# A change to a kernel

A Trainium2 kernel in raw Bass. Each change is traced through the code before it is run; then its result is given, and at the end why.

## The inputs

From the reference program:

~~~python
D_MODEL = 1024
BATCH = 1
SEQ = 1024
DEPTH = 2
CHUNK = 64
Q_BLOCK = 128
N_MIXERS = 2
N_DIFF_LAYERS = (DEPTH + N_MIXERS - 1) // N_MIXERS
N_MLA_LAYERS = DEPTH // N_MIXERS
DA_HEAD_DIM = 64
DA_HEADS = D_MODEL // (2 * DA_HEAD_DIM)
MLA_HEADS = 16
MLA_NOPE = 64
MLA_ROPE = 32
MLA_V = 64
MLA_Q_LORA = 512
MLA_KV_LORA = 256
ROPE_THETA = 10000.0
REL_BUCKETS = 32
REL_MAX_DIST = 128
D_FF = 4 * D_MODEL
DEEPNORM_ALPHA = (2 * DEPTH) ** 0.25
DEEPNORM_BETA = (8 * DEPTH) ** -0.25
LN_EPS = 1e-5
RMS_EPS = 1e-6
kernel_name = 'hybrid_diffattn_mla_deepnorm_adaln_encoder'
F32 = jnp.float32
~~~

The reference program's inputs, by name, type and shape:

~~~text
x: float32 [1, 1024, 1024]
c: float32 [1, 1024]
pos_offset: int32 [1]
ada_w: float32 [2, 1024, 6144]
ada_b: float32 [2, 6144]
ln_g: float32 [2, 2, 1024]
ln_b: float32 [2, 2, 1024]
rel_table: float32 [32, 8]
da_w_qkv: float32 [1, 1024, 3072]
da_w_o: float32 [1, 1024, 1024]
da_lam_q1: float32 [1, 64]
da_lam_k1: float32 [1, 64]
da_lam_q2: float32 [1, 64]
da_lam_k2: float32 [1, 64]
da_subln_w: float32 [1, 128]
mla_w_down: float32 [1, 1024, 800]
mla_q_norm_w: float32 [1, 512]
mla_w_uq: float32 [1, 512, 1536]
mla_kv_norm_w: float32 [1, 256]
mla_w_ukv: float32 [1, 256, 2048]
mla_w_o: float32 [1, 1024, 1024]
ffn_w1: float32 [2, 1024, 4096]
ffn_w2: float32 [2, 4096, 1024]
~~~

## The kernel

This version passes the check below. Parts that the changes do not touch are left out, as marked.

~~~python
import math
from contextlib import ExitStack
import concourse.bass as bass
from concourse import mybir
F32 = mybir.dt.float32
F32R = mybir.dt.float32r
I32 = mybir.dt.int32
ALU = mybir.AluOpType
ACT = mybir.ActivationFunctionType
P = 128
D = 1024
S = 1024
KT = D // P
HALF = 512
NH = S // HALF
NQ = S // P
DEPTH = 2
D_FF = 4 * D
CHUNK = 64
HEADS0 = 8
HD = 64
HEADS1 = 16
NOPE, ROPE, VD = 64, 32, 64
Q_LORA, KV_LORA = 512, 256
QT, KVT = Q_LORA // P, KV_LORA // P
REL_BUCKETS, REL_MAX_DIST = 32, 128
ALPHA = (2 * DEPTH) ** 0.25
LN_EPS, RMS_EPS = 1e-5, 1e-6
LAM_INIT = 0.8 - 0.6 * math.exp(-0.3 * 0)
# ... lines 30 to 32 left out
BW = 512
# ... lines 34 to 70 left out
def rel_ranges():
    nb, exact = REL_BUCKETS // 2, REL_BUCKETS // 4
    def bucket(rel):
# ... lines 74 to 79 left out
        return n + (nb if rel > 0 else 0)
    runs, start = [], -(S - 1)
    for r in range(-(S - 1), P + 1):
# ... lines 83 to 86 left out
def encoder(nc, x, c, pos_offset, ada_w, ada_b, ln_g, ln_b, rel_table, w_qkv, w_o0, lq1, lk1, lq2,
            lk2, subln_w, w_down, q_norm_w, w_uq, kv_norm_w, w_ukv, w_o1, ffn_w1, ffn_w2, consts, out,
            o_d, z_d, bias_d, bias_t):
    ctx = ExitStack()
    with ctx:
        def sb(name, shape, dt=F32):
            return ctx.enter_context(nc.sbuf_tensor(name, shape, dt))
        def ps(name, cols):
# ... lines 95 to 102 stand in the diff
        ada = sb("ada", [P, 2, 2, BW])
        acc = sb("acc", [P, BW])
        tmp = sb("tmp", [P, 4, HALF])
        ostage = sb("ostage", [P, 2, PAIR])
        cst = sb("cst", [P, P + 2])
        ones = sb("ones", [P, P])
        mod = sb("mod", [P, DEPTH * 48])
        adab = sb("adab", [P, DEPTH * 48])
        vec = sb("vec", [P, 79])
        cact = sb("cact", [P, KT])
        aff = sb("aff", [P, 7, KT])
# ... lines 114 to 119 left out
        def q0(comp, swapped): return H[:, (2 * swapped + comp) * S:(2 * swapped + comp + 1) * S]
        def k0(p, comp): return H[:, (4 + 2 * p + comp) * S:(5 + 2 * p + comp) * S]
        V0 = H[:, 8 * S:10 * S].rearrange("p (a b e) -> p a b e", a=2, b=NQ)
        AT0 = H[:, 10 * S:14 * S].rearrange("p (a b q) -> p a b q", a=2, b=NQ)
        AT = H[:, 12 * S:16 * S].rearrange("p (a b q) -> p a b q", a=2, b=NQ)
        AT_EVEN = H[:, 9 * S:12 * S].rearrange("p (a b q) -> p a b q", a=2, b=NQ - 2)
        def at1(pair): return AT if pair % 2 else AT_EVEN
        def q1(p, a): return H[:, (4 * p + a) * S:(4 * p + a + 1) * S]
        def k1(p, a): return H[:, (4 * p + 2 + a) * S:(4 * p + 3 + a) * S]
        V1 = H[:, 8 * S:9 * S].rearrange("p (b e) -> p b e", b=NQ)
        def prob(s): return X[:, 2 * (s % 2), :], X[:, 2 * (s % 2) + 1, :]
# ... lines 131 to 137 stand in the diff
        def rope_a(n): return tmp[:, 2 * n, :]
        def rope_b(n): return tmp[:, 2 * n + 1, :]
        prob1 = [X[:, 0, :], X[:, 1, :]]
        def neg_max(s): return soft[:, s % 4:s % 4 + 1]
        def row_sum(s): return soft[:, 4 + s:5 + s]
        def row_inv(s): return soft[:, 4 + NQ + s:5 + NQ + s]
        def rn_sq(hf): return X[:, 6, hf * HALF:(hf + 1) * HALF]
        def rn_bank(k, hf): return ((MUB, VARB), (TB[:, :], VB[:, :]))[k][hf]
        KR = slice(NOPE, NOPE + ROPE)
        MR = slice(NOPE + ROPE, NOPE + ROPE + NQ)
        PA = [ps("PA0", HALF), ps("PA1", HALF)]
        SC = [ps("SC0", S), ps("SC1", S)]
        TB = ps("TB", HALF)
        VB = ps("VB", HALF)
        def t1_bank(p, ix): return (TB, PA[1])[(13 * p + ix) % 2]
        dense_bank = [PA[0][:, :], PA[1][:, :], SC[0][:, 0:HALF], SC[0][:, HALF:S]]
        def ln_tmp(m, hf):
            if m == 3 or (m != 1 and hf == 1):
                return ada[:, :, :, :].rearrange("p a b n -> p (a b) n")
            return tmp
        ln_sum = [ostage[:, :, :].rearrange("p a n -> p (a n)"), acc[:, :]]
        eps_ln, eps_rms = st[:, 11:12], st[:, 12:13]
        MUB, VARB = SC[1][:, 0:HALF], SC[1][:, HALF:S]
        def ln_banks(m, hf): return (TB[:, :], VB[:, :]) if hf else (MUB, VARB)
        def half(hf): return slice(hf * HALF, (hf + 1) * HALF)
        consts_in = sem("consts_in"); vecs_in = sem("vecs_in"); x_in = [sem("x_in0"), sem("x_in1")]; rel_in = sem("rel_in")
        w_in = [sem("w_in0"), sem("w_in1")]; w_hi = sem("w_hi"); w_lo = sem("w_lo");
        swap_in = [sem("swap_in0"), sem("swap_in1")]
        ada_in = [sem("ada_in0"), sem("ada_in1")]; ada_macs = sem("ada_macs")
        modp = sem("modp"); mod_done = sem("mod_done")
        d_ready = sem("d_ready"); d_evac = sem("d_evac"); relu_done = sem("relu_done"); h_hi = sem("h_hi")
        h_ready = sem("h_ready")
        ones_set = sem("ones_set"); vec_t = sem("vec_t"); vec_done = sem("vec_done")
        dve_seq = sem("dve_seq"); act_seq = sem("act_seq"); pool_seq = sem("pool_seq")
        lam_e = sem("lam_e"); lam_d = sem("lam_d"); lam_p = sem("lam_p"); lam_set = sem("lam_set")
# ... lines 173 to 180 stand in the diff
        fin_y = sem("fin_y"); fin_t = sem("fin_t"); fin_e = sem("fin_e"); fin_out = [sem("fo0"), sem("fo1")]
        pos_set = sem("pos_set"); rope_arg = sem("rope_arg"); rope_set = sem("rope_set")
        ln_l = sem("ln_l"); ln_m = sem("ln_m"); ln_f = sem("ln_f"); mask_rows = sem("mask_rows"); pos_in = sem("pos_in"); rn_l = sem("rn_l")
        rn_q = sem("rn_q"); rn_s = sem("rn_s"); rn_m = sem("rn_m"); rn_r = sem("rn_r"); rn_h = sem("rn_h")
        cq_ready = sem("cq_ready")
        rope_done_k = sem("rope_done_k"); k_dup = sem("k_dup"); o_in = sem("o_in"); o_last = sem("o_last")
        def head_sems(l):
            return {n: sem(f"{n}{l}") for n in (
                "pj_ready", "pj_hi", "qk_evac", "v_evac", "s_ready", "s_max", "nm_ready", "p_ready",
# ... lines 190 to 192 left out
        A_G, A_B, A_AG, A_AB, A_GATE, A_SUB, A_T = range(7)
        def modv(l, k):
            return mod[:, l * 48 + 8 * k:l * 48 + 8 * k + 8]
        def lng(l, k): return vec[:, 8 + (2 * l + k) * 8:16 + (2 * l + k) * 8]
        def lnb(l, k): return vec[:, 40 + (2 * l + k) * 8:48 + (2 * l + k) * 8]
        class Seq:
            def __init__(self, eng, s):
                self.eng, self.sem, self.base, self.n = eng, s, 0, 0
            def __call__(self, ins):
                ins.then_inc(self.sem, 1)
                self.n += 1
                self.eng.wait_ge(self.sem, self.base + self.n)
# ... lines 205 to 217 left out
        def _(sp):
            def load_slab(g0, hi, src, kt):
                slot = g0 % 2
                if g0 >= 2:
                    sp.wait_ge(w_lo, g0 + 2 * hi - 1)
                sp.dma_start(raw[:, slot, 0:kt * P].rearrange("p (t n) -> p t n", n=P), src)\
                    .then_inc(w_in[slot], 16)
# ... lines 225 to 227 left out
            sp.dma_start(tmp[0:96, 0, 0:P], ada_b.rearrange("l (j p) -> (l j) p", p=P)).then_inc(vecs_in, 16)
            sp.dma_start(tmp[0:8, 1, 0:P], c.rearrange("o (j p) -> (o j) p", p=P)).then_inc(vecs_in, 16)
            sp.dma_start(tmp[8:40, 1, 0:P], ln_g.rearrange("l k (j p) -> (l k j) p", p=P)).then_inc(vecs_in, 16)
            sp.dma_start(tmp[40:72, 1, 0:P], ln_b.rearrange("l k (j p) -> (l k j) p", p=P)).then_inc(vecs_in, 16)
            sp.dma_start(tmp[72:73, 1, 0:P], subln_w).then_inc(vecs_in, 16)
            sp.dma_start(tmp[73:77, 1, 0:P], q_norm_w.rearrange("o (j p) -> (o j) p", p=P)).then_inc(vecs_in, 16)
            sp.dma_start(tmp[77:79, 1, 0:P], kv_norm_w.rearrange("o (j p) -> (o j) p", p=P)).then_inc(vecs_in, 16)
            with nc.allow_non_contiguous_dma(reason="256 words"):
                sp.dma_start(lam[0:HEADS0, 4:4 + REL_BUCKETS], rel_table.rearrange("b h -> h b")).then_inc(rel_in, 16)
# ... lines 237 to 257 stand in the diff
            def store_o(l, h, pair, rows):
                s = HS[l]
                sp.wait_ge(s["o_lo"], 4 * h + pair + 1)
                sp.dma_start(o_d[bass.ds(rows * h, rows), :, pair * PAIR:(pair + 1) * PAIR],
                             ostage[0:rows, :, :]).then_inc(s["o_stored"], 16)
            def load_o(l, t0, t1, done=o_in):
                for a in range(2):
                    sp.dma_start(U[:, a, t0:t1, :].bitcast(F32),
                                 o_d.rearrange("(t p) a s -> a p t s", p=P)[a, :, t0:t1, :]).then_inc(done, 16)
            def load_z(hf):
                sp.dma_start(X[:, :, half(hf)], z_d.rearrange("t p s -> p t s")[:, :, half(hf)]).then_inc(z_in[hf], 16)
            def heads0(h0, i, last=False):
# ... lines 270 to 276 left out
                if final:
                    sp.wait_ge(HS[0]["pj_ready"], 6 * HEADS0)
# ... lines 279 to 341 left out
            def load_swapped(slot, kt, cols):
                view = raw[:, slot, 0:kt * P].rearrange("p (t n) -> p t n", n=P)
                for dst, src in swap:
                    sp.dma_start(view[:, :, 96 + dst:96 + dst + ROPE // 2], cols(src)).then_inc(swap_in[slot], 16)
            k0_col = Q_LORA + KV_LORA
            for hf in range(NH):
                g = G_DOWN + hf * DOWN_TILES
                for j in range(QT + KVT):
                    load_slab(g + j, 0, w_src(w_down, j, KT), KT)
                    if j == 3:
                        sp.wait_ge(ln_z, KT * (NH + hf + 1))
                        sp.dma_start(z_d.rearrange("t p s -> p t s")[:, :, half(hf)], X[:, :, half(hf)])\
                            .then_inc(zs_out[hf], 16)
                g_kr = g + QT + KVT
                sp.wait_ge(w_lo, g_kr - 1)
# ... lines 357 to 359 left out
            def uq_slab(g0, hi, h):
                slot = g0 % 2
                sp.wait_ge(w_lo, g0 + 2 * hi - 1)
                head = w_uq.rearrange("(t p) n -> p t n", p=P)
                sp.dma_start(raw[:, slot, 0:QT * P].rearrange("p (t n) -> p t n", n=P)[:, :, 0:96],
                             head[:, :, bass.ds(h * 96, 96)]).then_inc(w_in[slot], 16)
# ... lines 366 to 372 left out
            def heads1(h0, i, last=False):
# ... lines 374 to 382 left out
                if final:
                    sp.wait_ge(HS[1]["pj_ready"], 4 * HEADS1)
# ... lines 385 to 395 left out
            for n in range(KT * NH):
                hf, t = n // KT, n % KT
                sp.wait_ge(fin_e, n + 1)
                sp.dma_start(out[0, hf * HALF:(hf + 1) * HALF, t * P:(t + 1) * P]
                             .rearrange("(q p) d -> p q d", p=P),
                             tmp[:, 2 + n % 2, :].rearrange("p (q d) -> p q d", d=P)).then_inc(fin_out[n % 2], 16)
            for k in range(2):
                sp.wait_ge(fin_out[k], 16 * KT)
        @block.gpsimd
        def _(pool):
            own = Seq(pool, pool_seq)
# ... lines 407 to 414 stand in the diff
                pool.dma_start(bias[p], bias_t[bass.ds(h, 1), :, :].rearrange("a p s -> (a p) s")).then_inc(bias_in[p], 16)
                pool.wait_ge(bias_in[p], 16 * (k + 1))
                half = st[0:CHUNK, 13:14].to_broadcast([CHUNK, CHUNK])
                nc.gpsimd.tensor_tensor(bias[p][0:CHUNK, S - CHUNK:S], half, half, ALU.add)\
                    .then_inc(bias_masked, 1)
            pool.wait_ge(rel_in, 16)
            for n, (r0, r1, b) in enumerate(rel_ranges()):
# ... lines 422 to 437 stand in the diff
                    if not (isinstance(h, int) and h == 0):
                        pool.wait_ge(HS[0]["s_max"], 16 * h)
                    bias_load((h0 + 1) % 2, h + 1, (h0 + 1) // 2 + i)
                ada_loads(0, 4 + h, 4 + h)
            heads0(0, 0)
            heads0(1, 0)
            with pool.Fori(1, HEADS0 // 2 - 1) as i:
# ... lines 445 to 448 left out
            def residual(m, hf):
                for t in range(KT):
                    pool.wait_ge(ln_u, KT * (NH * m + hf) + t + 1)
                    nc.gpsimd.tensor_scalar(X[:, t, half(hf)], X[:, t, half(hf)], aff[:, A_AG, t:t + 1],
                                            aff[:, A_AB, t:t + 1], ALU.mult, ALU.add).then_inc(ln_z, 1)
# ... lines 454 to 458 left out
            pool.wait_ge(mod_done, 2 * BLOCKS)
# ... lines 460 to 487 left out
            for k in range(2):
# ... lines 489 to 494 left out
                nc.gpsimd.tensor_scalar(late, eye, MASKED, 1.0, ALU.mult, ALU.mult).then_inc(mask_rows, 1)
# ... lines 496 to 526 left out
            with pool.Fori(0, HEADS1 // 2 - 1) as i:
# ... lines 528 to 534 left out
            pool.wait_ge(HS[1]["rope_done"], NH * HEADS1)
            for hf in range(NH):
                residual(2, hf)
        @block.scalar
        def _(act):
            def split_hi(g0, hi, kt, products, count):
                slot = g0 % 2
                act.wait_ge(w_in[slot], 16 * (g0 // 2 + hi + 1))
# ... lines 543 to 564 stand in the diff
                cols = slice(n0 * HALF, (n0 + 1) * HALF)
                act.wait_ge(a0["pj_ready"], 6 * h + piece + 1)
                if j == 1:
                    nc.scalar.activation(vT[:, cols], PA[n0][:, :], ACT.Copy).then_inc(a0["v_evac"], 1)
                    return
                for comp in range(2):
                    src = PA[n0][comp * HD:(comp + 1) * HD, :]
                    if j == 0:
                        ins = nc.scalar.activation(k0(p, comp)[comp * HD:(comp + 1) * HD, cols], src, ACT.Copy)
                    else:
                        for swapped in range(2):
                            r0 = (comp + swapped) % 2 * HD
                            ins = nc.scalar.activation(q0(comp, swapped)[r0:r0 + HD, cols], src, ACT.Copy, scale=SCALE0)
                ins.then_inc(a0["pj_hi"], 1)
            def copy_t(s, ix, hi_dst, src):
                act.wait_ge(s["t_ready"], ix + 1)
                nc.scalar.activation(hi_dst, src, ACT.Copy).then_inc(s["t_hi"], 1)
# ... lines 582 to 594 left out
            def scale0(h, s):
                act.wait_ge(a0["a_raw"], NQ * h + s + 1)
                w = prob(s)[0][:, 0:(s + 1) * P]
                nc.scalar.activation(w, w, ACT.Copy, scale=st[:, 8:9]).then_inc(a0["a_ready"], 1)
            def a_hi(h, s, part):
                dst, nb = at_group(0, s, part, AT0)
                copy_t(a0, 14 * h + group_of0(s, part), dst, t_psum(nb))
            def rms_of_pair(h, pair):
# ... lines 603 to 606 left out
                nc.scalar.activation(orstd, orstd, ACT.Exp, scale=-0.5).then_inc(a0["r_ready"], 1)
            def out_hi(s, h, pair, rows, src):
# ... lines 609 to 611 left out
                nc.scalar.activation(ostage[0:rows, 0, :].bitcast(F32R), src, ACT.Copy).then_inc(s["o_hi"], 1)
            def out_square(h, pair):
                act.wait_ge(a0["o_ready"], 4 * h + pair + 1)
                nc.scalar.activation(osq, VB[:, 0:PAIR], ACT.Square).then_inc(a0["o_sq"], 1)
            def heads0(h0, i, last=False):
# ... lines 617 to 619 left out
                for s in range(NQ):
# ... lines 621 to 643 left out
                    scale0(h, s)
                    if square is not None:
                        rms_of_pair(*square)
                    if s == 0 and not proj:
                        split_hi(G_WO0, 0, KT, a0["pj_ready"], 6 * HEADS0)
                    if proj and s == 0:
                        split_hi(g0, 3 * i, KT, a0["pj_ready"], 6 * h + 4)
                    if proj and s == 1:
# ... lines 652 to 661 stand in the diff
            heads0(1, 0)
            with act.Fori(1, HEADS0 // 2 - 1) as i:
                heads0(0, i)
                heads0(1, i)
            heads0(0, HEADS0 // 2 - 1, True)
            heads0(1, HEADS0 // 2 - 1, True)
            for part in range(2):
# ... lines 669 to 673 left out
            def ln_act(m, hf, step):
                n, scratch = NH * m + hf, ln_tmp(m, hf)
                def square(k):
# ... lines 677 to 680 left out
                    nc.scalar.activation(dst, X[:, 2 * k:2 * k + 2, half(hf)], ACT.Square).then_inc(ln_q[hf], 1)
# ... lines 682 to 690 left out
                elif step == 4:
# ... lines 692 to 695 left out
                    nc.scalar.activation(scratch[:, 3, :], scratch[:, 3, :], ACT.Exp, scale=-0.5).then_inc(ln_r, 1)
                for t in LN_TILES.get(step, ()):
                    act.wait_ge(ln_n, 4 * n + t // 2 + 1)
                    if m == 3:
                        if KT * hf + t >= 2:
                            act.wait_ge(fin_t, KT * hf + t - 1)
                        nc.scalar.activation(tmp[:, t % 2, :], X[:, t, half(hf)], ACT.Identity,
                                             scale=aff[:, A_G, t:t + 1], bias=aff[:, A_B, t:t + 1]).then_inc(fin_y, 1)
                        continue
                    nc.scalar.activation(U[:, 0, t, half(hf)], X[:, t, half(hf)], ACT.Identity,
                                         scale=aff[:, A_G, t:t + 1], bias=aff[:, A_B, t:t + 1]).then_inc(ln_h, 1)
                    if t >= 2:
                        act.wait_ge(ln_u, KT * n + t - 1)
                    nc.scalar.activation(scratch[:, t % 2, :], X[:, t, half(hf)], ACT.Identity,
                                         scale=aff[:, A_G, t:t + 1], bias=aff[:, A_B, t:t + 1]).then_inc(ln_f, 1)
# ... lines 711 to 718 left out
            def mlp(l, g, e):
                def squared_relu(n, m, b, bank, hi):
                    act.wait_ge(d_ready, n + 1)
                    act.wait_ge(d_evac, n - 1)
                    nc.scalar.activation(tmp[:, b, :], bank, ACT.Relu).then_inc(relu_done, 1)
                    act.wait_ge(relu_done, m + 1)
                    nc.scalar.activation(hi, tmp[:, b, :], ACT.Square).then_inc(h_hi, 1)
# ... lines 726 to 764 left out
            def sine_tables():
                act.wait_ge(rope_arg, NH)
                nc.scalar.preload_act_table_set("trig_and_small")
                nc.scalar.activation(sinT[KR, :], sinT[KR, :], ACT.Sin, scale=cst[KR, P + 1:P + 2]).then_inc(rope_set, 1)
# ... lines 769 to 775 left out
            def rms(k, hf, tiles):
                act.wait_ge(rn_s, (QT + KVT) * hf + (QT if k == 0 else QT + KVT))
                bank = rn_bank(k, hf)
                nc.scalar.activation(bank, bank, ACT.Ln, scale=1.0 / (tiles * P), bias=eps_rms).then_inc(rn_l, 1)
                act.wait_ge(rn_l, 2 * hf + k + 1)
                nc.scalar.activation(bank, bank, ACT.Exp, scale=-0.5).then_inc(rn_r, 1)
            def latents_hi(hf, t0, t1):
                act.wait_ge(d_ready, E_DOWN + DOWN_TILES * (hf + 1))
                for t in range(t0, t1):
                    act.wait_ge(rn_m, (QT + KVT) * hf + t + 1)
                    nc.scalar.activation(U[:, 0, t, half(hf)], X[:, t, half(hf)], ACT.Copy).then_inc(rn_h, 1)
            def latent_evac(hf, j):
                n = E_DOWN + DOWN_TILES * hf + j
                bank = dense_bank[n % 4]
                act.wait_ge(d_ready, n + 1)
                if j == QT + KVT:
                    act.wait_ge(ln_u, KT * NH * 2)
                    nc.scalar.activation(rope_a(hf)[KR, :], bank[KR, :], ACT.Copy)
                    nc.scalar.activation(rope_b(hf)[KR, :], bank[96:96 + ROPE, :], ACT.Copy).then_inc(d_evac, 1)
                    return
                if j == 0:
                    act.wait_ge(zs_out[hf], 16)
# ... lines 798 to 800 left out
                nc.scalar.activation(rn_sq(hf), bank, ACT.Square).then_inc(rn_q, 1)
                nc.scalar.activation(X[:, j, half(hf)], bank, ACT.Copy).then_inc(d_evac, 1)
# ... lines 803 to 827 left out
            def copy_piece(p, h, piece, bank):
                kv, n0 = piece % 2, piece // 2
                cols = slice(n0 * HALF, (n0 + 1) * HALF)
                act.wait_ge(a1["pj_ready"], 4 * h + piece + 1)
                if kv:
                    nc.scalar.activation(vT1[NOPE:P, cols], bank[NOPE:P, :], ACT.Copy).then_inc(a1["v_evac"], 1)
# ... lines 834 to 841 left out
            def p_hi(h, p, s, part):
                ix = group_of(s, part)
                dst, nb = at_group(0, s, part, at1(s // 2))
# ... lines 845 to 847 left out
            def out_bottom(h, pair):
                act.wait_ge(a1["o_ready"], 4 * h + pair + 1)
                nc.scalar.activation(obot[0:VD, :], VB[VD:P, 0:PAIR], ACT.Copy).then_inc(a1["o_sq"], 1)
# ... lines 851 to 892 left out
            wo_phase(1, G_WO1, E_WO1, a1["pj_ready"], 4 * HEADS1)
# ... lines 894 to 897 left out
        def _(dve):
            own = Seq(dve, dve_seq)
            def split_lo(g0, hi, kt):
                slot = g0 % 2
                dve.wait_ge(w_hi, g0 + 2 * hi + 1)
                nc.vector.tensor_tensor(W[:, slot, 1, 0:kt * P], raw[:, slot, 0:kt * P],
                                        W[:, slot, 0, 0:kt * P].bitcast(F32), ALU.subtract).then_inc(w_lo, 1)
# ... lines 905 to 911 stand in the diff
                    ins = nc.vector.tensor_scalar(acc[:, :], src, by, None, ALU.mult)
                else:
                    dve.wait_ge(ada_macs, 8 * nb + t)
                    ins = nc.vector.scalar_tensor_tensor(acc[:, :], src, by, acc[:, :], ALU.mult, ALU.add)
                ins.then_inc(ada_macs, 1)
            def mod_add(nb, cols):
                dve.wait_ge(modp, nb + 1)
                nc.vector.tensor_tensor(mod[:, cols], VB[:, HALF - 4:HALF], adab[:, cols], ALU.add).then_inc(mod_done, 1)
            own(nc.vector.memset(ones[:, :], 1.0))
# ... lines 921 to 924 left out
            nc.vector.tensor_copy(adab[:, :], TB[:, 0:96])
            nc.vector.tensor_copy(vec[:, :], TB[:, 96:175]).then_inc(vec_done, 1)
            dve.wait_ge(vecs_in, 16 * 11)
            for k in range(2):
                q = tmp[0:1, 3, 2 * k * HD:(2 * k + 1) * HD]
                kk = tmp[0:1, 3, (2 * k + 1) * HD:(2 * k + 2) * HD]
                ins = nc.vector.tensor_tensor_reduce(out=acc[0:1, k * HD:(k + 1) * HD], in0=q, in1=kk, scale=1.0,
                                                     scalar=0.0, op0=ALU.mult, op1=ALU.add, accum_out=lam[0:1, k:k + 1])
            ins.then_inc(lam_d, 1)
            dve.wait_ge(sig_e, 1)
            own(nc.vector.tensor_scalar(cact[:, :], cact[:, :], 1.0, None, ALU.add))
            own(nc.vector.reciprocal(cact[:, :], cact[:, :]))
            own(nc.vector.tensor_tensor(cact[:, :], cact[:, :], vec[:, 0:KT], ALU.mult))
            dve.wait_ge(lam_e, 1)
            nc.vector.scalar_tensor_tensor(lam[0:1, 2:3], lam[0:1, 1:2], LAM_INIT, lam[0:1, 0:1],
                                           ALU.subtract, ALU.subtract).then_inc(lam_set, 1)
            dve.wait_ge(lam_p, 1)
            own(nc.vector.tensor_copy(lam[:, 3:4], VB[:, 0:1]))
# ... lines 943 to 973 stand in the diff
            def at_group(a, qi, part, at):
                b0, b1 = 4 * part, min(qi + 1, 4 * part + 4)
                off = (qi % 2) * P
                return at[:, a, b0:b1, off:off + P], b1 - b0
            a0 = HS[0]
            def a_lo(h, s, part):
                dst, nb = at_group(1, s, part, AT0)
                lo_t(a0, 14 * h + group_of0(s, part), dst, TB[:, 0:nb * P].rearrange("p (b q) -> p b q", q=P),
                     at_group(0, s, part, AT0)[0])
            def max0(h, p, s):
                n = (s + 1) * P
                for comp in range(2):
                    dve.wait_ge(a0["s_ready"], 2 * (NQ * h + s) + comp + 1)
                    nc.vector.memset(st[:, 16 + comp:17 + comp], 0.0)
                    nc.vector.tensor_tensor_reduce(out=prob(s)[comp][:, 0:n], in0=SC[comp][:, 0:n],
                                                   in1=bias[p][:, S - n:S], scale=1.0, scalar=-3e38, op0=ALU.add,
                                                   op1=ALU.max, accum_out=st[:, comp:comp + 1]).then_inc(a0["s_max"], 1)
                dve.wait_ge(a0["s_max"], 2 * (NQ * h + s + 1))
                nc.vector.tensor_scalar(st[:, 4:6], st[:, 0:2], -1.0, None, ALU.mult).then_inc(a0["nm_ready"], 1)
            def lo_piece0(p, h, piece):
                j, n0 = piece // 2, piece % 2
                cols = slice(n0 * HALF, (n0 + 1) * HALF)
                dve.wait_ge(a0["pj_hi"], 4 * h + n0 + (2 if j else 0) + 1)
# ... lines 997 to 1017 left out
            def heads0(h0, i, last=False):
# ... lines 1019 to 1023 left out
                for s in range(NQ):
# ... lines 1025 to 1037 left out
                    nc.vector.scalar_tensor_tensor(prob(s)[0][:, 0:n], prob(s)[1][:, 0:n], st[:, 10:11],
                                                   prob(s)[0][:, 0:n], ALU.mult, ALU.add).then_inc(a0["a_raw"], 1)
# ... lines 1040 to 1052 left out
                    for t in MACS.get(s, ()):
                        ada_mac(4 + h, t)
                    if s == 2 and not is_first(h):
                        mod_add(3 + h, block_cols(0, 3 + h))
# ... lines 1057 to 1059 left out
                        norm_out(*norm)
                    if s == 0 and not proj:
                        split_lo(G_WO0, 0, KT)
                    if proj and s == 0:
                        split_lo(g0, 3 * i, KT)
                    if proj and s == 1:
                        split_lo(g0 + 1, 3 * i, KT)
# ... lines 1067 to 1078 stand in the diff
            heads0(0, 0)
            heads0(1, 0)
            with dve.Fori(1, HEADS0 // 2 - 1) as i:
                heads0(0, i)
                heads0(1, i)
            heads0(0, HEADS0 // 2 - 1, True)
            heads0(1, HEADS0 // 2 - 1, True)
            own.leave(HEADS0)
# ... lines 1087 to 1091 left out
            mod_add(3 + HEADS0, block_cols(0, 3 + HEADS0))
            def gate(l, k):
                own(nc.vector.tensor_scalar(aff[:, A_GATE, :], modv(l, k), 1.0, None, ALU.add))
            def affine(m):
# ... lines 1096 to 1099 left out
                if m == 1:
                    dve.wait_ge(mod_done, 2 * BLOCKS)
# ... lines 1102 to 1112 left out
            def gated_add(n, bank, j, hf):
# ... lines 1114 to 1119 left out
                nc.vector.scalar_tensor_tensor(tile, bank, by, tile, ALU.mult, ALU.add).then_inc(d_evac, 1)
# ... lines 1121 to 1130 left out
            def ln_dve(m, hf, step):
# ... lines 1132 to 1142 left out
                if step == 0:
# ... lines 1144 to 1146 left out
                    nc.vector.tensor_scalar(ln_sum[hf], ln_banks(m, hf)[0], 1.0 / D, None, ALU.mult).then_inc(ln_m, 1)
# ... lines 1148 to 1156 left out
                elif step == 4:
                    dve.wait_ge(ln_r, n + 1)
                    for k in range(4):
                        tiles = X[:, 2 * k:2 * k + 2, half(hf)]
                        nc.vector.tensor_tensor(tiles, tiles, scratch[:, 3, :].unsqueeze(1).to_broadcast([P, 2, HALF]),
                                                ALU.mult).then_inc(ln_n, 1)
                for t in LN_TILES.get(step, ()):
                    if m == 3:
# ... lines 1165 to 1168 left out
                        nc.vector.tensor_copy(tmp[:, 2 + t % 2, :], ln_banks(m, hf)[t % 2]).then_inc(fin_e, 1)
# ... lines 1170 to 1174 left out
            def wo_phase(l, g, e):
                dve.wait_ge(mod_done, BLOCKS * (l + 1))
                gate(l, 2)
                for i in range(WO_SLABS):
                    hf, j = (i - 1) // KT, (i - 1) % KT
                    if i:
                        if j == 0:
                            dve.wait_ge(z_in[hf], 16 * (l + 1))
# ... lines 1183 to 1190 left out
            def mlp(l, g, e):
                def squared_relu(n, m, b, bank, hi, lo):
# ... lines 1193 to 1197 left out
                    nc.vector.tensor_tensor(lo, tmp[:, 2 + b, :], hi.bitcast(F32), ALU.subtract).then_inc(h_ready, 1)
# ... lines 1199 to 1255 left out
            def norm_latents(k, hf, t0, t1, w0):
                dve.wait_ge(rn_r, 2 * hf + k + 1)
                for t in range(t0, t1):
                    tile = X[:, t, half(hf)]
                    nc.vector.scalar_tensor_tensor(tile, tile, vec[:, w0 + t - t0:w0 + t - t0 + 1], rn_bank(k, hf),
                                                   ALU.mult, ALU.mult).then_inc(rn_m, 1)
# ... lines 1262 to 1289 left out
            def lo_piece(p, h, piece, bank):
                kv, n0 = piece % 2, piece // 2
                cols = slice(n0 * HALF, (n0 + 1) * HALF)
                dve.wait_ge(a1["pj_hi"], 4 * h + piece + 1)
# ... lines 1294 to 1297 left out
                if not is_first(h):
                    dve.wait_ge(a1["rope_done"], 2 * h - 1 + n0)
# ... lines 1300 to 1302 left out
                nc.vector.scalar_tensor_tensor(rope_b(n0)[KR, :], bank[96:96 + ROPE, :], SCALE1, sinT[KR, cols],
                                               ALU.mult, ALU.mult).then_inc(a1["r_in"], 1)
# ... lines 1305 to 1314 left out
            def p_lo(h, p, s, part):
                ix = group_of(s, part)
                dst, nb = at_group(1, s, part, at1(s // 2))
# ... lines 1318 to 1321 left out
            def sum_out(h, pair):
                dve.wait_ge(a1["o_sq"], 4 * h + pair + 1)
                dve.wait_ge(a1["o_lo"], 4 * h + pair)
                nc.vector.tensor_tensor(osum[0:VD, :], VB[0:VD, 0:PAIR], obot[0:VD, :], ALU.add).then_inc(a1["o_sum"], 1)
# ... lines 1326 to 1377 left out
        def _(pe):
            mm = nc.tensor.matmul
            def product(bank, slot, moving, cols, kts, first, last):
                for kt in kts:
                    for a, b in SPLIT:
                        ins = mm(bank, W[:, slot, a, kt * P:(kt + 1) * P], moving(b, kt)[:, cols],
                                 start=kt == first and (a, b) == SPLIT[0], stop=kt == last and (a, b) == SPLIT[-1])
                return ins
            def transpose_to(out_ap, in_ap):
                n = in_ap.shape[0]
                r0 = 0 if n == P else (NOPE if n == P - NOPE else 0)
                return nc.tensor.transpose(out_ap, in_ap, ident[r0:r0 + n, r0:r0 + n])
            pe.wait_ge(consts_in, 16)
            pe.wait_ge(vecs_in, 16 * 11)
            transpose_to(TB[:, 0:96], tmp[0:96, 0, 0:P])
            transpose_to(TB[:, 96:175], tmp[0:79, 1, 0:P]).then_inc(vec_t, 1)
            pe.wait_ge(ones_set, 1)
            pe.wait_ge(lam_set, 1)
            mm(VB[:, 0:1], ones[0:1, :], lam[0:1, 2:3], start=True, stop=True).then_inc(lam_p, 1)
            def mod_block(nb):
                pe.wait_ge(ada_macs, 8 * nb + 8)
                for k in range(4):
# ... lines 1400 to 1421 stand in the diff
            def proj0(g0, hi, h, piece, part):
                j, n0 = piece // 2, piece % 2
                cols = slice(n0 * HALF, (n0 + 1) * HALF)
                if part == 0:
                    pe.wait_ge(w_lo, g0 + j + 2 * hi + 1)
                    if j == 0 and not is_first(h):
                        pe.wait_ge(a0["q_evac"], 2 * h - 1 + n0)
                    if j == 1:
                        pe.wait_ge(a0["k_evac"], 2 * h + 1 + n0)
                    if j == 2:
                        pe.wait_ge(a0["v_evac"], 2 * h + 1 + n0)
                ins = product(PA[n0][:, :], (g0 + j) % 2, u_tile, cols, range(4 * part, 4 * part + 4), 0, KT - 1)
                if part == 1:
                    ins.then_inc(a0["pj_ready"], 1)
# ... lines 1436 to 1474 left out
            def square_sum(h, pair):
                pe.wait_ge(a0["o_sq"], 4 * h + pair + 1)
                mm(VB[:, PAIR:2 * PAIR], ones[:, :], osq, start=True, stop=True).then_inc(a0["ms_ready"], 1)
            def heads0(h0, i, last=False):
# ... lines 1479 to 1485 left out
                for s in range(NQ):
# ... lines 1487 to 1507 left out
                    if s == 2 and not is_first(h):
                        pe.wait_ge(a0["o_fin"], 4 * h)
                        mod_block(3 + h)
                    projection(s, 1)
                    if s == 2 and not is_first(h):
                        pe.wait_ge(mod_done, 4 + h)
                    if s in (2, 4, 6):
# ... lines 1515 to 1523 stand in the diff
            heads0(0, 0)
            heads0(1, 0)
            with pe.Fori(1, HEADS0 // 2 - 1) as i:
                heads0(0, i)
                heads0(1, i)
            heads0(0, HEADS0 // 2 - 1, True)
            heads0(1, HEADS0 // 2 - 1, True)
# ... lines 1531 to 1535 left out
            mod_block(3 + HEADS0)
            pe.wait_ge(mod_done, 4 + HEADS0)
            def dense(g0, hi, ev, bank0, moving, ready):
                pe.wait_ge(w_lo, g0 + 2 * hi + 1)
# ... lines 1540 to 1544 left out
            def half_product(g, n, moving, hf, tile_ready=None, between=None):
                pe.wait_ge(w_lo, g + 1)
                if n >= 4:
                    pe.wait_ge(d_evac, n - 3)
                for kt in range(KT):
                    if kt == KT // 2 and between is not None:
                        between()
                    if tile_ready is not None:
                        pe.wait_ge(ln_u, tile_ready + kt + 1)
# ... lines 1554 to 1557 left out
            def ln_mean(m, hf):
                pe.wait_ge(ln_s, NH * m + hf + 1)
                mm(ln_banks(m, hf)[0], ones[:, :], ln_sum[hf], start=True, stop=True).then_inc(ln_mu, 1)
# ... lines 1561 to 1573 left out
            def wo_phase(l, g, e):
                pe.wait_ge(o_in, 32 * (l + 1))
                for kts in (range(0, KT - 1), range(KT - 1, KT)):
                    for i in range(2):
                        if kts[0] == 0:
                            pe.wait_ge(w_lo, g + i + 1)
# ... lines 1580 to 1632 left out
            for i in range(NH * DOWN_TILES):
# ... lines 1634 to 1638 left out
                if j:
# ... lines 1640 to 1644 left out
                    mm(rn_bank(k, hf), ones[:, :], rn_sq(hf), start=t == t0, stop=t == t1 - 1).then_inc(rn_s, 1)
            a1 = HS[1]
            def proj1(g0, hi, h, piece, bank):
                kv, n0 = piece % 2, piece // 2
                cols = slice(n0 * HALF, (n0 + 1) * HALF)
                pe.wait_ge(w_lo, g0 + kv + 2 * hi + 1)
                if not is_first(h):
                    pe.wait_ge(a1["qk_evac"], 4 * h + piece)
                elif piece >= 2:
                    pe.wait_ge(a1["qk_evac"], piece - 1)
                t0, kts = ((0, QT), (QT, KVT))[kv]
                product(bank[:, :], (g0 + kv) % 2, lambda b, kt: U[:, b, t0 + kt, :], cols, range(kts), 0, kts - 1)\
                    .then_inc(a1["pj_ready"], 1)
# ... lines 1658 to 1722 left out
            for piece in range(4):
                pe.wait_ge(cq_ready, (QT, QT + KVT, 2 * QT + KVT, 2 * (QT + KVT))[piece])
                if piece < 2:
                    pe.wait_ge(d_evac, E_WO1 - 1 + piece)
# ... lines 1727 to 1751 left out
def shape_constants():
# ... lines 1753 to 1755 left out
    half = ROPE // 2
# ... lines 1757 to 1761 left out
def kernel(**inputs):
# ... lines 1763 to 1777 left out
    z_d = nc.dram_tensor("residual", [KT, P, S], F32, kind="Internal").ap()
    bias_d = nc.dram_tensor("bias_by_position", [HEADS0, S + P - 1], F32, kind="Internal").ap()
# ... lines 1780 to 1783 left out
~~~

## The check

Each version is built for the chip and then run in the instruction-level simulator with its race detector on. The run must end, and the outputs must be finite and agree with the reference within bounds. A version can fail by a data race, a semaphore race, a deadlock, NaN or inf, wrong values, a read of memory that it has not written, or a refusal by the build. The simulator fills memory that was never written with NaN and refuses most reads of bytes that still belong to an earlier tile. The race detector takes semaphore waits and drains, with what follows from them, as order. Queue order serves between TensorE's matmuls and transposes, except in the row-tile case below; on another engine it does not order a compute instruction's write after an earlier compute instruction's read, whatever the distance. It also counts as data races, when nothing orders them, two engines on one PSUM bank and 32-partition quadrant, reads included; two matmuls from different row tiles of one tiling mode into one bank and quadrant; and two Pool instructions in which different Q7 cores both read or both write the same 16 partitions, the cores being counted from each operand's start partition. A wait on an engine's compute instruction covers its earlier compute instructions. Most reads of SBUF or PSUM bytes last written under another tensor's name are refused, padding included.

## Change 1, to the kernel above

~~~diff
--- before.py
+++ after.py
@@ -95,8 +95,12 @@
             return ctx.enter_context(nc.psum_tensor(name, [P, cols], F32))
         def sem(name):
             return ctx.enter_context(nc.semaphore(name))
+        with nc.sbuf_tensor("x_rows", [P, KT, S], F32) as xin, nc.sbuf_tensor("bias_row", [P, KT * S], F32) as brow:
+            pass
         U = sb("U", [P, 2, KT, S], F32R)
         X = sb("X", [P, KT, S])
+        with nc.sbuf_tensor("ada_first", [P, KT, 2 * S], F32) as ada0:
+            pass
         H = sb("H", [P, 16 * S], F32R)
         raw = sb("raw", [P, 2, KT * P])
         W = sb("W", [P, 2, 2, KT * P], F32R)
@@ -131,7 +135,8 @@
         bias = [X[:, 4, :], X[:, 5, :]]
         vT = X[:, 6, :]
         osq, oraw, orstd, ofin = (X[:, 7, i * PAIR:(i + 1) * PAIR] for i in range(4))
-        bvec = X[0:HEADS0, 6:8, :].rearrange("p a s -> p (a s)")[:, 0:bias_d.shape[1]]
+        bvec = brow[0:HEADS0, 0:bias_d.shape[1]]
+        acc0 = ada[:, :, :, :].rearrange("p a b n -> p (a b n)")
         vT1 = X[:, 5, :]
         sinT, cosT = (ada[:, k, :, :].rearrange("p a n -> p (a n)") for k in range(2))
         obot, osum = X[:, 4, 0:PAIR], X[:, 4, PAIR:2 * PAIR]
@@ -173,8 +178,8 @@
         sig_e = sem("sig_e");
         bvec_set = sem("bvec_set"); bvec_out = sem("bvec_out"); bias_spread = sem("bias_spread")
         bias_in = [sem("bias_in0"), sem("bias_in1")]; bias_masked = sem("bias_masked")
-        xt = sem("xt"); x_u = sem("x_u"); x_hi = sem("x_hi"); x_z = sem("x_z"); x_lo = sem("x_lo")
-        z_out = [sem("z_out0"), sem("z_out1")]; z_in = [sem("z_in0"), sem("z_in1")]; zs_out = [sem("zs_out0"), sem("zs_out1")]
+        xt = sem("xt"); ada0_in = sem("ada0_in"); aff_set = sem("aff_set"); x_hi = sem("x_hi"); x_z = sem("x_z"); x_lo = sem("x_lo")
+        z_out = sem("z_out"); z_in = [sem("z_in0"), sem("z_in1")]; zs_out = [sem("zs_out0"), sem("zs_out1")]
         ln_s = sem("ln_s"); ln_mu = sem("ln_mu"); ln_d = sem("ln_d"); ln_q = [sem("ln_q0"), sem("ln_q1")]; ln_a = [sem("ln_a0"), sem("ln_a1")]
         ln_var = sem("ln_var"); ln_r = sem("ln_r"); ln_n = sem("ln_n"); ln_h = sem("ln_h"); ln_u = sem("ln_u")
         ln_z = sem("ln_z")
@@ -237,21 +242,19 @@
             for k, v in enumerate((lq1, lk1, lq2, lk2)):
                 sp.dma_start(tmp[0:1, 3, k * HD:(k + 1) * HD], v).then_inc(vecs_in, 16)
             def x_rows(k):
-                sp.dma_start(X[:, 4 * k:4 * k + 4, :],
+                sp.dma_start(xin[:, 4 * k:4 * k + 4, :],
                              x[0, k * HALF:(k + 1) * HALF, :].rearrange("(t p) d -> p t d", p=P))\
                     .then_inc(x_in[k], 16)
             x_rows(0)
+            x_rows(1)
             sp.dma_start(posi[:, :], pos_offset.rearrange("(o n) -> o n", o=1).to_broadcast([P, 1])).then_inc(pos_in, 16)
             qkv_slab(0, 0, 0, 0)
             qkv_slab(1, 0, 0, 1)
             sp.wait_ge(bvec_set, 1)
             sp.dma_start(bias_d, bvec).then_inc(bvec_out, 16)
-            sp.wait_ge(bvec_out, 16)
-            x_rows(1)
-            for n in range(KT * NH):
-                t, hf = n // NH, n % NH
-                sp.wait_ge(x_z, n + 1)
-                sp.dma_start(z_d[t, :, hf * HALF:(hf + 1) * HALF], tmp[:, 2 + n % 2, :]).then_inc(z_out[n % 2], 16)
+            for t in range(KT):
+                sp.wait_ge(x_z, NH * (t + 1))
+                sp.dma_start(z_d[t, :, :], X[:, t, :]).then_inc(z_out, 16)
             qkv_slab(2, 0, 0, 2)
             qkv_slab(3, 0, 1, 0)
             qkv_slab(4, 0, 1, 1)
@@ -407,8 +410,7 @@
             def ada_loads(l, b, nb):
                 src = ada_w[l].rearrange("(t p) n -> p t n", p=P)
                 for u in range(KT // 2):
-                    if not (isinstance(nb, int) and 4 * nb + u < 2):
-                        pool.wait_ge(ada_macs, 8 * nb + 2 * u - 2)
+                    pool.wait_ge(ada_macs, 8 * nb + 2 * u - 2)
                     pool.dma_start(ada[:, u % 2, :, :],
                                    src[:, 2 * u:2 * u + 2, bass.ds(b * BW, BW)]).then_inc(ada_in[u % 2], 16)
             def bias_load(p, h, k):
@@ -422,16 +424,16 @@
                 ins = nc.gpsimd.tensor_copy(bvec[:, r0 + S - 1:r1 + S - 1],
                                             lam[0:HEADS0, 4 + b:5 + b].to_broadcast([HEADS0, r1 - r0]))
             ins.then_inc(bvec_set, 1)
-            ada_loads(0, 0, 0)
-            with pool.Fori(1, 4) as b:
-                ada_loads(0, b, b)
+            pool.wait_ge(ada0_in, 16 * KT // 2)
             pool.wait_ge(bvec_out, 16)
             pool.dma_start(bias_t, bass.AP(tensor=bias_d.tensor, offset=P - 1,
                                            ap=[[bias_d.shape[1], HEADS0], [-1, P], [1, S]])).then_inc(bias_spread, 16)
             pool.wait_ge(bias_spread, 16)
             pool.wait_ge(ones_set, 1)
-            pool.wait_ge(xt, KT * NH)
+            pool.wait_ge(z_out, 16 * KT)
+            pool.wait_ge(x_lo, KT * NH)
             bias_load(0, 0, 0)
+            pool.wait_ge(modp, 4)
             def heads0(h0, i, last=False):
                 h = h0 + 2 * i
                 if not (last and h0 % 2):
@@ -543,22 +545,25 @@
                 if products is not None:
                     act.wait_ge(products, count)
                 nc.scalar.activation(W[:, slot, 0, 0:kt * P], raw[:, slot, 0:kt * P], ACT.Copy).then_inc(w_hi, 1)
+            for u in range(KT // 2):
+                act.dma_start(ada0[:, 2 * u:2 * u + 2, :],
+                              ada_w[0].rearrange("(t p) n -> p t n", p=P)[:, 2 * u:2 * u + 2, 0:2 * S]).then_inc(ada0_in, 16)
             nc.scalar.preload_act_table_set("natural_log_exp_and_others")
             act.wait_ge(vec_done, 1)
             nc.scalar.activation(cact[:, :], vec[:, 0:KT], ACT.Exp, scale=-1.0).then_inc(sig_e, 1)
             act.wait_ge(lam_d, 1)
             nc.scalar.activation(lam[0:1, 0:2], lam[0:1, 0:2], ACT.Exp).then_inc(lam_e, 1)
-            split_hi(0, 0, KT, None, 0)
             for n in range(KT * NH):
                 t, hf = n // NH, n % NH
-                cols = slice(hf * HALF, (hf + 1) * HALF)
-                bank = (PA + [TB, VB])[n % 4]
                 act.wait_ge(xt, n + 1)
-                act.wait_ge(x_u, n + 1)
-                nc.scalar.activation(U[:, 0, t, cols], tmp[:, n % 2, :], ACT.Copy).then_inc(x_hi, 1)
-                if n >= 2:
-                    act.wait_ge(z_out[n % 2], 16 * (n // 2))
-                nc.scalar.activation(tmp[:, 2 + n % 2, :], bank[:, 0:HALF], ACT.Copy, scale=ALPHA).then_inc(x_z, 1)
+                nc.scalar.activation(X[:, t, half(hf)], dense_bank[n % 4], ACT.Copy, scale=ALPHA).then_inc(x_z, 1)
+            split_hi(0, 0, KT, None, 0)
+            split_hi(1, 0, KT, None, 0)
+            act.wait_ge(aff_set, 1)
+            for n in range(KT * NH):
+                t, hf = n % KT, n // KT
+                nc.scalar.activation(U[:, 0, t, half(hf)], X[:, t, half(hf)], ACT.Identity, scale=aff[:, A_G, t:t + 1],
+                                     bias=modv(0, 0)[:, t:t + 1]).then_inc(x_hi, 1)
             a0 = HS[0]
             def copy_piece0(p, h, piece):
                 j, n0 = piece // 2, piece % 2
@@ -652,10 +657,10 @@
                         split_hi(g0 + 1, 3 * i, KT, a0["pj_ready"], 6 * h + 6)
                     if proj and s == 3:
                         split_hi(g0 + 2, 3 * i, KT, a0["pj_ready"], 6 * h + 8)
-            split_hi(1, 0, KT, None, 0)
             copy_piece0(0, 0, 0)
             copy_piece0(0, 0, 1)
             split_hi(2, 0, KT, a0["pj_ready"], 2)
+            act.wait_ge(z_out, 16 * KT)
             for piece in range(2, 6):
                 copy_piece0(0, 0, piece)
             heads0(0, 0)
@@ -905,7 +910,7 @@
             def ada_mac(nb, t):
                 slot = (t // 2) % 2
                 if t % 2 == 0:
-                    dve.wait_ge(ada_in[slot], 32 * nb + 16 * (t // 4) + 16)
+                    dve.wait_ge(ada_in[slot], 32 * (nb - 4) + 16 * (t // 4) + 16)
                 src, by = ada[:, slot, t % 2, :], cact[:, t:t + 1]
                 if t == 0:
                     dve.wait_ge(modp, nb)
@@ -943,31 +948,39 @@
             def block_cols(l, b):
                 return bass.ds(l * 48 + 4 * b, 4)
             for t in range(KT):
-                ada_mac(0, t)
-            mod_add(0, block_cols(0, 0))
-            with dve.Fori(1, 4) as b:
-                for t in range(KT):
-                    ada_mac(b, t)
-                mod_add(b, block_cols(0, b))
+                dve.wait_ge(ada0_in, 16 * (t // 2 + 1))
+                if t == 0:
+                    ins = nc.vector.tensor_scalar(acc0, ada0[:, t, :], cact[:, t:t + 1], None, ALU.mult)
+                else:
+                    dve.wait_ge(ada_macs, 4 * t)
+                    ins = nc.vector.scalar_tensor_tensor(acc0, ada0[:, t, :], cact[:, t:t + 1], acc0, ALU.mult, ALU.add)
+                ins.then_inc(ada_macs, 4)
+                if t == 4:
+                    split_lo(0, 0, KT)
+                    split_lo(1, 0, KT)
+            own(nc.vector.tensor_scalar(aff[:, A_SUB, 0:1], vec[:, 72:73], 1.0 - LAM_INIT, None, ALU.mult))
+            dve.wait_ge(modp, 4)
+            nc.vector.tensor_tensor(mod[:, 0:16], VB[:, HALF - 16:HALF], adab[:, 0:16], ALU.add).then_inc(mod_done, 4)
             dve.wait_ge(mod_done, 4)
-            own(nc.vector.tensor_scalar(aff[:, A_G, :], modv(0, 1), 1.0, None, ALU.add))
-            own(nc.vector.tensor_scalar(aff[:, A_SUB, 0:1], vec[:, 72:73], 1.0 - LAM_INIT, None, ALU.mult))
-            split_lo(0, 0, KT)
-            def x_lo_half(n):
-                t, cols = n // NH, slice(n % NH * HALF, (n % NH + 1) * HALF)
+            own(nc.vector.tensor_scalar(aff[:, A_T, :], modv(0, 1), 1.0, None, ALU.add))
+            nc.vector.tensor_scalar(aff[:, A_G, :], aff[:, A_T, :], 1.0 / ALPHA, None, ALU.mult).then_inc(aff_set, 1)
+            dve.wait_ge(aff_set, 1)
+            dve.wait_ge(bvec_out, 16)
+            def x_full(n):
+                t, cols = n % KT, half(n // KT)
+                if n >= 2:
+                    dve.wait_ge(x_lo, n - 1)
+                own(nc.vector.tensor_scalar(tmp[:, n % 2, :], X[:, t, cols], aff[:, A_G, t:t + 1], modv(0, 0)[:, t:t + 1],
+                                            ALU.mult, ALU.add))
+            dve.wait_ge(x_z, KT * NH)
+            x_full(0)
+            for n in range(KT * NH):
+                if n + 1 < KT * NH:
+                    x_full(n + 1)
                 dve.wait_ge(x_hi, n + 1)
+                t, cols = n % KT, half(n // KT)
                 nc.vector.tensor_tensor(U[:, 1, t, cols], tmp[:, n % 2, :], U[:, 0, t, cols].bitcast(F32),
                                         ALU.subtract).then_inc(x_lo, 1)
-            for n in range(KT * NH):
-                t = n // NH
-                dve.wait_ge(xt, n + 1)
-                if n >= 2:
-                    dve.wait_ge(x_lo, n - 1)
-                nc.vector.tensor_scalar(tmp[:, n % 2, :], (PA + [TB, VB])[n % 4][:, 0:HALF], aff[:, A_G, t:t + 1],
-                                        modv(0, 0)[:, t:t + 1], ALU.mult, ALU.add).then_inc(x_u, 1)
-                if n:
-                    x_lo_half(n - 1)
-            x_lo_half(KT * NH - 1)
             def lo_t(s, ix, dst, src, hi_ap):
                 dve.wait_ge(s["t_hi"], ix + 1)
                 nc.vector.tensor_tensor(dst, src, hi_ap.bitcast(F32), ALU.subtract).then_inc(s["t_evac"], 1)
@@ -1067,12 +1080,12 @@
                     if proj and s == 3:
                         split_lo(g0 + 2, 3 * i, KT)
                 own.end_body()
-            split_lo(1, 0, KT)
             lo_piece0(0, 0, 0)
             lo_piece0(0, 0, 1)
             split_lo(2, 0, KT)
             lo_piece0(0, 0, 4)
             lo_piece0(0, 0, 5)
+            dve.wait_ge(z_out, 16 * KT)
             dve.wait_ge(pos_in, 16)
             nc.vector.tensor_copy(st[:, 15:16], posi[:, :]).then_inc(pos_set, 1)
             own.enter()
@@ -1400,22 +1413,19 @@
                     ins = mm(VB[:, HALF - 4 + k:HALF - 3 + k], acc[:, k * P:(k + 1) * P], ones[:, 0:1],
                              start=True, stop=True)
                 ins.then_inc(modp, 1)
-            mod_block(0)
-            with pe.Fori(1, 4) as b:
-                pe.wait_ge(mod_done, b)
-                mod_block(b)
             for n in range(KT * NH):
                 t, hf = n // NH, n % NH
-                bank = (PA + [TB, VB])[n % 4]
                 if n < NH:
                     pe.wait_ge(x_in[hf], 16)
-                if n == 3:
-                    pe.wait_ge(mod_done, 4)
                 if n >= 4:
                     pe.wait_ge(x_z, n - 3)
                 for q in range(4):
-                    ins = transpose_to(bank[:, q * P:(q + 1) * P], X[:, 4 * hf + q, t * P:(t + 1) * P])
+                    ins = transpose_to(dense_bank[n % 4][:, q * P:(q + 1) * P], xin[:, 4 * hf + q, t * P:(t + 1) * P])
                 ins.then_inc(xt, 1)
+            pe.wait_ge(ada_macs, 32)
+            for k in range(16):
+                ins = mm(VB[:, HALF - 16 + k:HALF - 15 + k], acc0[:, k * P:(k + 1) * P], ones[:, 0:1], start=True, stop=True)
+            ins.then_inc(modp, 4)
             a0 = HS[0]
             def u_tile(b, kt):
                 return U[:, b, kt, :]
@@ -1515,9 +1525,14 @@
                         values0(h, s // 2 - 1)
                     elif s == 0 and not is_first(h):
                         values0(h - 1, 3)
-            pe.wait_ge(x_lo, KT * NH)
             pe.wait_ge(x_z, KT * NH)
-            for piece in range(6):
+            for n0 in range(NH):
+                pe.wait_ge(w_lo, 1)
+                for kt in range(KT):
+                    pe.wait_ge(x_lo, KT * n0 + kt + 1)
+                    ins = product(PA[n0][:, :], 0, u_tile, half(n0), (kt,), 0, KT - 1)
+                ins.then_inc(a0["pj_ready"], 1)
+            for piece in range(2, 6):
                 for part in range(2):
                     proj0(G_QKV, 0, 0, piece, part)
             scores0(0, 0, 0)
~~~

### Trace

1. Hunks in order.
- Allocation: `xin` (32 KiB per partition) and `brow` (32 KiB) are opened and closed before `U` (64 KiB). `ada0` (8 x 2048 x 4 = 64 KiB) is opened and closed before `H` (64 KiB).
- Views: `bvec` moves to `brow`; `acc0` is all of `ada`, 2048 words.
- Semaphores: `x_u` goes, `ada0_in` and `aff_set` come, `z_out` becomes one.
- SP: both `x_rows` go to `xin`; eight z stores read `X[:, t, :]`.
- Pool: blocks 0 to 3 of `ada_loads` go; new waits are `ada0_in` 64, `z_out` 128, `x_lo` 16 and `modp` 4.
- ACT: four DMAs into `ada0` on one semaphore; `x_z` fills X; splits 0 and 1; `x_hi` reads X; a `z_out` wait.
- DVE: eight wide macs into `acc0`, splits inside them, one add for `mod[:, 0:16]`, `x_full`, `x_lo`, a `z_out` wait.
- PE: transposes use `dense_bank`; 16 one-column matmuls; the first two pieces are gated per kt.

2. Do the aliases fit? `xin` lies on `U[:, 0]`, `brow` on `U[:, 1]`, `ada0` on H. No peak grows: 64 KiB lies under 64 KiB each time. ACT writes `U[:, 0]` only after its x_z loop passed `act.wait_ge(xt, n + 1)` with n = 15, so every transpose has read `xin`. DVE writes `U[:, 1]` after `dve.wait_ge(bvec_out, 16)`, so the DMA has read `bvec`. H is first written in `copy_piece0` after `pj_ready`, which follows `x_lo`, which follows every read of `ada0` on DVE. All three are closed by those waits.

3. Wide macs, data arrival. ACT issues u = 0, 1, 2, 3 back to back, each `.then_inc(ada0_in, 16)`, with no wait between. DVE runs `dve.wait_ge(ada0_in, 16 * (t // 2 + 1))`: t = 0 and 1 want 16, t = 2 and 3 want 32, t = 4 and 5 want 48, t = 6 and 7 want 64. Does 16 mean that DMA 0 has landed? Each DMA has 128 partitions outermost, so k = 16 and sixteen SDMA engines each post +1. With four in flight, 16 can be, say, 12 increments of DMA 0 and 4 of DMA 1. The Trainium skill's DMA page says that two DMAs in flight sharing one semaphore let the later one's early engine completions fill the count, and asks for one semaphore per in-flight slot. It also says completion is not FIFO per issuing engine. The waits of 16, 32 and 48 can each be met by different increments; only 64 is a full total.

4. Does something else order them? Before t = 0, DVE waits `lam_p`, `sig_e` and the like; none depends on `ada0_in`. The Pool's wait for 64 sits on Pool and leads to `bias_t`; DVE's t = 0 does not wait on it. Nothing covers the wait at 16. The printed multi-DMA uses differ: `vecs_in` is awaited only at its total of 16 * 11, `x_in` is two semaphores, and `ada_in` has one per slot with the next load held by `ada_macs`. The finding stands.

5. `ada_macs` counts. Eight instructions of +4 give 32, the old four blocks of 8. The RAW wait `4 * t` matches. Pool's `ada_loads` for nb = 4: u = 0 wants 30, met only at 32; u = 1 wants 32; u = 2 wants 34, after two new macs. The load overwrites `ada`, which holds `acc0`; PE's reads of it end before `modp` reaches 4, and `pool.wait_ge(modp, 4)` comes before `heads0`. `ada_mac` for nb = 4 waits `32 * 0 + 16` and then 32, matching two loads per slot; nb = 5 begins at 48. Increments of 4 from compute engines are unusual beside the skill's "by 1" rule; all come from one engine in order, so the counts work, though the builder's view is not printed.

6. Modulation. Sixteen columns `VB[:, 496:512]` take blocks 0 to 3; `modp` +4 and `mod_done` +4 agree with later waits of `4 + h`. Does PE hit VB while DVE copies `VB[:, 0:1]`? That copy precedes the macs on DVE with its own wait, and PE waits `ada_macs` 32. Closed.

7. Transposes. `dense_bank` rotates PA0, PA1 and the two banks of SC0. n = 4 waits `x_z` 1, n = 15 waits 12; ACT reads another bank than PE writes. PE then waits `x_z` 16 before PA is reused.

8. ACT reads back its own X: is x_z 13 to 16 ordered before x_hi? PE's side proves only 12. But DVE's `split_lo(0, 0, KT)` at t = 4 waits `w_hi` 1, an ACT instruction issued after the x_z loop, and `aff_set` follows it; ACT waits `aff_set`. That wait covers its earlier ones, so the read-back is ordered.

9. `x_full`. n = 2 waits `x_lo` 1, so tmp slot 0 has been read; n = 15 waits 14. `x_lo` n needs `x_hi` n + 1. X holds ALPHA times x and `A_G` is divided by ALPHA, so both the ACT and DVE values are (1 + scale) x + shift. No value fault.

10. X reuse. `bias_load(0, 0, 0)` writes `X[:, 4]` after `z_out` 128 and `x_lo` 16; ACT waits `z_out` before `vT`; DVE waits it before `prob`. `z_out` shares one semaphore among eight stores, but each printed wait wants the total of 128, so it differs from step 3.

11. Progress. PE's first pieces wait `w_lo` 1 and `x_lo` 1..16, whose order n = 8*hf + t matches `KT * n0 + kt + 1`. SP loads slab 2 after z stores that need only `x_z`, and `split_hi(2)` comes after that. ACT needs slabs 0 and 1, which SP loads before `bvec_set`. DVE at t = 4 needs `w_hi`, which needs `xt` 16, and PE reaches that without `ada_macs`. No cycle appears.

12. Weighing. Layout, counts, bank use and progress hold in the printed lines. The one fault is `ada0_in`: three partial waits on a semaphore with four unordered DMAs in flight. It is met at DVE's first wide mac, before any other candidate. It would be reported as a wait that different increments can meet, rather than as wrong numbers. The doubt is whether the detector treats DMAs of one queue as finishing in order; the skill states that they do not. The forecast is a semaphore race.

Verdict before the run: it fails with a semaphore race (chance of passing: 27 in 100).

### Result

The version failed with a semaphore race.

~~~text
SemaphoreRace: DVE (I-5059) waits for semaphore $139 ada0_in >= 16, which can be met by Activation (I-1742) (incremented it to 16) and also by Activation (I-1745) (incremented it to 64): on hardware the wait may pass after either.
~~~

## Trying a fix

Step 3 found this fault. DVE's wait for `ada0_in` >= 16 is the one at t = 0; I-1742 (to 16) and I-1745 (to 64) fit the first and fourth of ACT's four loads. Two alternating semaphores, each with one load in flight, make every count unambiguous.

~~~diff
--- before.py
+++ after.py
@@ -179,5 +179,5 @@
         bvec_set = sem("bvec_set"); bvec_out = sem("bvec_out"); bias_spread = sem("bias_spread")
         bias_in = [sem("bias_in0"), sem("bias_in1")]; bias_masked = sem("bias_masked")
-        xt = sem("xt"); ada0_in = sem("ada0_in"); aff_set = sem("aff_set"); x_hi = sem("x_hi"); x_z = sem("x_z"); x_lo = sem("x_lo")
+        xt = sem("xt"); ada0_in = [sem("ada0_in0"), sem("ada0_in1")]; aff_set = sem("aff_set"); x_hi = sem("x_hi"); x_z = sem("x_z"); x_lo = sem("x_lo")
         z_out = sem("z_out"); z_in = [sem("z_in0"), sem("z_in1")]; zs_out = [sem("zs_out0"), sem("zs_out1")]
         ln_s = sem("ln_s"); ln_mu = sem("ln_mu"); ln_d = sem("ln_d"); ln_q = [sem("ln_q0"), sem("ln_q1")]; ln_a = [sem("ln_a0"), sem("ln_a1")]
@@ -425,5 +425,6 @@
                                             lam[0:HEADS0, 4 + b:5 + b].to_broadcast([HEADS0, r1 - r0]))
             ins.then_inc(bvec_set, 1)
-            pool.wait_ge(ada0_in, 16 * KT // 2)
+            for k in range(2):
+                pool.wait_ge(ada0_in[k], 16 * KT // 4)
             pool.wait_ge(bvec_out, 16)
             pool.dma_start(bias_t, bass.AP(tensor=bias_d.tensor, offset=P - 1,
@@ -547,6 +548,8 @@
                 nc.scalar.activation(W[:, slot, 0, 0:kt * P], raw[:, slot, 0:kt * P], ACT.Copy).then_inc(w_hi, 1)
             for u in range(KT // 2):
+                if u >= 2:
+                    act.wait_ge(ada0_in[u % 2], 16 * (u // 2))
                 act.dma_start(ada0[:, 2 * u:2 * u + 2, :],
-                              ada_w[0].rearrange("(t p) n -> p t n", p=P)[:, 2 * u:2 * u + 2, 0:2 * S]).then_inc(ada0_in, 16)
+                              ada_w[0].rearrange("(t p) n -> p t n", p=P)[:, 2 * u:2 * u + 2, 0:2 * S]).then_inc(ada0_in[u % 2], 16)
             nc.scalar.preload_act_table_set("natural_log_exp_and_others")
             act.wait_ge(vec_done, 1)
@@ -949,5 +952,5 @@
                 return bass.ds(l * 48 + 4 * b, 4)
             for t in range(KT):
-                dve.wait_ge(ada0_in, 16 * (t // 2 + 1))
+                dve.wait_ge(ada0_in[t // 2 % 2], 16 * (t // 4 + 1))
                 if t == 0:
                     ins = nc.vector.tensor_scalar(acc0, ada0[:, t, :], cact[:, t:t + 1], None, ALU.mult)
~~~

ACT issues loads 2 and 3 only after loads 0 and 1 have reached 16 on the same semaphore, so their increments follow those that DVE's waits count. The waits at 32 are totals, and Pool still waits for all four loads. The new ACT waits depend only on issued loads, so no cycle arises. One semaphore is added; the total, partly in left-out lines, and a hidden second fault remain the risks. Chance of passing: 77 in 100.

The patched version passed the check.

The pass confirms that one load in flight per semaphore closes the race and that the added semaphore fits; the patched version was not run on a chip. The patch cures the fault but adds more order than needed: `act.wait_ge(ada0_in[u % 2], 16 * (u // 2))` gives up having all four loads in flight and holds ACT's later work, `sig_e` included, behind loads 0 and 1. A semaphore per load would need no such wait.

## Why change 1 failed

The deciding rule is on the Trainium skill's DMA page: a DMA's increments come from up to 16 SDMA engines that finish independently, so two DMAs in flight must not share a semaphore that is awaited at a partial count. Before the change, `ada_in` had one semaphore per slot, and `ada_macs` held back the slot's next load.

A chip could be harmed too (not run): by the skill page, early completions of later loads can fill the count while part of `ada0[:, 0, :]` has not landed, so the first multiply could read stale bytes.

The trace in hindsight. The forecast was right. Steps 3 and 4 decided it: the first set the partial waits against four loads in flight, and the second ruled out any other order. The message settles step 12's doubt: the checker does not take DMAs of one queue as finishing in order. The pass settles for the checker what step 5 left open, since the counting on `ada_macs`, by +4 to a total of 32, stands unchanged in the patched version. The single `z_out` of step 10 also stays there and passes, with every printed wait at 128. The run showed no second fault.

To carry over. When a change issues several DMAs back to back on one semaphore, compare every wait on it with the count that it reaches once all of them have landed. While they are in flight together, a wait for a smaller count does not show which load has landed, even if one engine issued them all. A smaller count is sound where the increments that it leaves out are ordered after the wait, or after the increments that it counts, as the patch arranges.
